# A change to a kernel

A Trainium2 kernel in raw Bass. Each change is traced through the code before it is run; then its result is given, and at the end why.

## The inputs

From the reference program:

~~~python
D_MODEL = 1024
BATCH = 1
SEQ = 256
DEPTH = 2
CHUNK = 64
Q_BLOCK = 2 * CHUNK
N_META = 16
HEAD_DIM = 64
ATT_W = D_MODEL // 2
ATT_HEADS = ATT_W // HEAD_DIM
CONV_W = D_MODEL // 4
CONV_K = 31
POOL_W = D_MODEL // 4
POOL_WINDOWS = (2, 4, 8, 16)
POOL_GROUPS = len(POOL_WINDOWS)
POOL_GROUP_W = POOL_W // POOL_GROUPS
N_BRANCH = 3
IN_W = 3 * ATT_W + ATT_HEADS + 2 * CONV_W + POOL_W + N_BRANCH * D_MODEL
D_FF = ((8 * D_MODEL // 3 + 127) // 128) * 128
N_EXPERTS = 8
TOP_K = 2
D_FF_EXPERT = 7 * D_MODEL // 2
N_DENSE = (DEPTH + 1) // 2
N_MOE = DEPTH // 2
NEG_INF = -1e30
kernel_name = "hybrid_fox_conformer_pool_moe_trunk"
_drawn_inputs = setup_inputs
def setup_inputs(seed: int = 0) -> dict:
    key = jax.random.key(seed)
    ks = iter(jax.random.split(key, 32))
    nrm = lambda shape, s: jax.random.normal(next(ks), shape, jnp.float32) * s
    gain = lambda shape: 1.0 + nrm(shape, 0.02)
    return {
        "x": nrm((BATCH, SEQ, D_MODEL), 1.0),
        "meta": nrm((N_META, D_MODEL), 1.0),
        "norm_mix": gain((DEPTH, D_MODEL)),
        "w_in": nrm((DEPTH, D_MODEL, IN_W), D_MODEL ** -0.5),
        "b_in": nrm((DEPTH, IN_W), 0.02),
        "q_norm": gain((DEPTH, HEAD_DIM)),
        "k_norm": gain((DEPTH, HEAD_DIM)),
        "w_attn_o": nrm((DEPTH, ATT_W, D_MODEL), ATT_W ** -0.5),
        "conv_w": nrm((DEPTH, CONV_K, CONV_W), CONV_K ** -0.5),
        "conv_b": nrm((DEPTH, CONV_W), 0.02),
        "conv_ln_g": gain((DEPTH, CONV_W)),
        "conv_ln_b": nrm((DEPTH, CONV_W), 0.02),
        "w_conv_o": nrm((DEPTH, CONV_W, D_MODEL), CONV_W ** -0.5),
        "pool_w": nrm((DEPTH, POOL_GROUPS, POOL_GROUP_W, POOL_GROUP_W), POOL_GROUP_W ** -0.5),
        "pool_scale": gain((DEPTH, POOL_W)),
        "w_pool_o": nrm((DEPTH, POOL_W, D_MODEL), POOL_W ** -0.5),
        "w_out": nrm((DEPTH, D_MODEL, D_MODEL), D_MODEL ** -0.5),
        "norm_ffn": gain((DEPTH, D_MODEL)),
        "w_ff_gate": nrm((N_DENSE, D_MODEL, D_FF), D_MODEL ** -0.5),
        "w_ff_up": nrm((N_DENSE, D_MODEL, D_FF), D_MODEL ** -0.5),
        "w_ff_down": nrm((N_DENSE, D_FF, D_MODEL), D_FF ** -0.5),
        "w_router": nrm((N_MOE, D_MODEL, N_EXPERTS), D_MODEL ** -0.5),
        "b_router": nrm((N_MOE, N_EXPERTS), 0.01),
        "w_e_gate": nrm((N_MOE, N_EXPERTS, D_MODEL, D_FF_EXPERT), D_MODEL ** -0.5),
        "w_e_up": nrm((N_MOE, N_EXPERTS, D_MODEL, D_FF_EXPERT), D_MODEL ** -0.5),
        "w_e_down": nrm((N_MOE, N_EXPERTS, D_FF_EXPERT, D_MODEL), D_FF_EXPERT ** -0.5),
    }
def setup_inputs(seed=0):
    import zlib
    import numpy as np
    out = dict(_drawn_inputs(seed))
    spreads = {}
    factors = {'q_norm': 4.259,
     'k_norm': 3.847,
     'pool_scale': 2.718,
     'conv_b': 3.209,
     'conv_ln_g': 3.131,
     'conv_ln_b': 4.129,
     'b_router': 2.857}
    for name, (base, spread) in spreads.items():
        noise = np.random.default_rng([zlib.crc32(name.encode()), seed]).standard_normal(out[name].shape)
        drawn = base * np.exp(spread * noise) if base else spread * noise
        out[name] = __import__('jax').numpy.asarray(drawn.astype(out[name].dtype))
    for name, factor in factors.items():
        out[name] = (out[name] * factor).astype(out[name].dtype)
    return out
~~~

## The kernel

This version passes the check below. Parts that the changes do not touch are left out, as marked.

~~~python
from contextlib import ExitStack
import numpy as np
import concourse.bass as bass
from concourse import mybir
# ... lines 5 to 10 stand in the diff
P = 128
BANK = 512
BANKS = 8
def trunk_program(nc, x, meta, norm_mix, w_in, b_in, q_norm, k_norm, w_attn_o, conv_w, conv_b, conv_ln_g,
                  conv_ln_b, w_conv_o, pool_w, pool_scale, w_pool_o, w_out, norm_ffn, w_ff_gate, w_ff_up,
                  w_ff_down, w_router, b_router, w_e_gate, w_e_up, w_e_down, out):
    _, SEQ, D = x.shape
    META = meta.shape[0]
    DEPTH, _, IN_W = w_in.shape
    HD = q_norm.shape[1]
    ATT_W = w_attn_o.shape[1]
    HEADS = ATT_W // HD
    TAPS, CONV_W = conv_w.shape[1:]
    GROUPS, GW = pool_w.shape[1:3]
    POOL_W = GROUPS * GW
    D_FF = w_ff_gate.shape[2]
    EXPERTS, D_FE = w_e_gate.shape[1], w_e_gate.shape[3]
    L = META + SEQ
    assert DEPTH == 2 and SEQ == 2 * P and META == 16 and 2 * HD == P and 2 * GW == P
    KD = D // P
    QT = ATT_W // P
    CT = CONV_W // P
    PT_ = POOL_W // P
    GT = 3 * KD
    FT = D_FF // P
    ET = D_FE // P
# ... lines 37 to 40 left out
    PAD_C = TAPS - 1
    PAD_P = 16
    EPS_RMS, EPS_LN = 1e-6, 1e-5
    NEG = -1e30
# ... lines 45 to 53 stand in the diff
        def cols(w, c0, n):
            return w[:, c0:c0 + n].rearrange("(k p) n -> p k n", p=P), w.shape[0] // P, n
        blocks.append((("conv", l), *cols(w_in[l], COL_CONV, 2 * CONV_W)))
        blocks.append((("pool", l), *cols(w_in[l], COL_POOL, POOL_W)))
        for i, part in enumerate("qkv"):
# ... lines 59 to 66 left out
        if l == 0:
            for i in range(0, FT, 4):
                n = min(4, FT - i) * P
                blocks.append((("ff_gate", i // 4), *cols(w_ff_gate[0], i * P, n)))
                blocks.append((("ff_up", i // 4), *cols(w_ff_up[0], i * P, n)))
            for half in range(2):
                for k in range(0, FT, 8):
# ... lines 74 to 90 stand in the diff
        order.append(("x", kt))
    for l in range(DEPTH):
        order += [("norm", l)] + ([("param", 0), ("param", 1)] if l == 0 else [])
        order += [("conv", l, i) for i in range(2 * CT)] + [("pool", l, i) for i in range(PT_)]
# ... lines 95 to 112 left out
        if l == 0:
            order += [("norm", "ffn")]
            for f in range(FT):
                order += [("ffg", f), ("ffu", f)]
            order += [("ffd", d) for d in range(KD)]
# ... lines 118 to 152 stand in the diff
        vtok = vtok_flat.rearrange("p (j n) -> p j n", j=3)
# ... lines 154 to 178 stand in the diff
        pw = sb("pw", [P, DEPTH, PT_, P])
        wr = sb("wr", [P, KD, EXPERTS])
        wrg = sb("wrg", [P, KD, EXPERTS])
# ... lines 182 to 188 left out
        frow = sb("frow", [HEADS, L])
        qgain = sb("qgain", [P, 2])
# ... lines 191 to 211 stand in the diff
        mx = sb("mx", [P, 2, 8])
        mi = sb("mi", [P, 2, 8], U32)
        mif = sb("mif", [P, 2, 8])
        oh0 = sb("oh0", [P, 2, EXPERTS])
        oh1 = sb("oh1", [P, 2, EXPERTS])
# ... lines 217 to 228 stand in the diff
        zeroed = sem("psum_zeroed")
        pw_zeroed = sem("pool_blocks_zeroed")
# ... lines 231 to 256 left out
        m_ready = sem("mixed_ready")
# ... lines 258 to 266 left out
        routed = sem("routed")
        comb_ready = sem("combine_ready")
# ... lines 269 to 285 stand in the diff
        C_MIX, C_FFN = 0, KD
        C_Q = 2 * KD
        C_K = C_Q + QT
# ... lines 289 to 321 left out
        for half in range(2):
# ... lines 323 to 325 left out
        def wait_used(eng, n):
            name = blocks[n][0]
            if name in down_used_at:
                eng.wait_ge(down_used, down_used_at[name])
# ... lines 330 to 337 stand in the diff
                eng.wait_ge(taken, n - BANKS + 1)
            return psum[n % BANKS]
        def ready_unit(eng, name):
            eng.wait_ge(psum_ready, unit[name] + 1)
            return psum[unit[name] % BANKS]
        def wait_taken(eng, name):
# ... lines 344 to 349 stand in the diff
            return (2, 1, 0) if l == 0 else (2, 1)
        def scored(l, h, n):
            return sum(len(score_tiles(i)) * HEADS for i in range(l)) + len(score_tiles(l)) * h + n
        class Steps:
            def __init__(self, eng, semaphore):
                self.eng, self.semaphore, self.n = eng, semaphore, 0
            def did(self, instruction):
                self.n += 1
                instruction.then_inc(self.semaphore, 1)
                return self.n
            def settle(self, n=None):
                self.eng.wait_ge(self.semaphore, self.n if n is None else n)
        def load_params(eng, l):
# ... lines 363 to 375 left out
            for g in range(GROUPS):
                b = GW * (g % 2)
                eng.dma_start(pw[b:b + GW, l, g // 2, b:b + GW], pool_w[l, g]).then_inc(s_par[l], 16)
        block = ctx.enter_context(nc.Block())
        @block.sync
        def _(sp):
            sp.dma_start(xload, x[0].rearrange("(j p) n -> p j n", p=P)).then_inc(s_x, 16)
            sp.dma_start(mload, meta).then_inc(s_x, 16)
            for n, (name, src, k, cols_) in enumerate(blocks):
                if n >= RING:
                    wait_used(sp, n - RING)
# ... lines 387 to 425 stand in the diff
        @block.gpsimd
        def _(pool):
            steps = Steps(pool, pool_step)
            pool.memset(ident[:, :], 0.0).then_inc(consts, 1)
            pool.memset(ones[:, :], 1.0).then_inc(consts, 1)
            pool.memset(mean_ones[:, :], 1.0 / CONV_W).then_inc(consts, 1)
            pool.memset(tri[:, :, :], 1.0).then_inc(consts, 1)
            pool.memset(upad[:, :, 0:PAD_C], 0.0).then_inc(consts, 1)
            pool.memset(ppad[:, :, 0:PAD_P], 0.0).then_inc(consts, 1)
            pool.iota(iota_i, pattern=[[1, SLOTS]], base=0, channel_multiplier=0).then_inc(consts, 1)
# ... lines 436 to 446 left out
            for l in range(DEPTH):
# ... lines 448 to 460 left out
                for g in range(GROUPS):
                    b, c, w = GW * (g % 2), g // 2, 2 ** (g + 1)
                    total = (psa, psb)[g % 2]
# ... lines 464 to 493 left out
        def _(pe):
# ... lines 495 to 497 left out
            def project(name, w, c0, rhs, kts, t0=0, out_rows=P):
                bank = free_unit(pe, name)
                for kt in range(kts):
                    mm = nc.tensor.matmul(bank[0:out_rows, t0:L], w[:, kt, c0:c0 + P], rhs(kt), start=(kt == 0), stop=(kt == kts - 1))
                mm.then_inc(psum_ready, 1)
            def norm_sum(name, k):
                bank = free_unit(pe, name)
                for kt in range(KD):
                    pe.wait_ge(sq_ready, k * KD + kt + 1)
                    mm = nc.tensor.matmul(bank[:, 0:L], ones[:, :], sq[:, kt, :], start=(kt == 0), stop=(kt == KD - 1))
# ... lines 508 to 511 left out
            for kt in range(KD):
# ... lines 513 to 515 left out
                for j in range(2):
                    tr = nc.tensor.transpose(bank[:, TOK[j + 1][0]:TOK[j + 1][0] + P], xload[:, j, c], ident[:, :])
# ... lines 518 to 523 left out
            for l in range(DEPTH):
# ... lines 525 to 610 left out
                def scores(h):
# ... lines 612 to 615 left out
                    for j in score_tiles(l):
                        a, n = TOK[j]
                        c0, keys = S_COL[j]
                        mm = nc.tensor.matmul(bank[0:n, c0:c0 + keys], qkT[b:b + HD, i, a:a + n], qkT[b:b + HD, QT + i, 0:keys],
# ... lines 620 to 670 left out
                if l == 0:
# ... lines 672 to 680 left out
                    for half in range(2):
                        banks = []
                        for k in range(KB):
# ... lines 684 to 686 left out
                            for d in range(4):
                                if k == 0:
                                    banks.append(free_unit(pe, ("ffd", 4 * half + d)))
                                for kt in range(ks):
# ... lines 691 to 693 left out
                                    mm = nc.tensor.matmul(banks[d][:, 0:L], w[:, kt, d * P:(d + 1) * P], hidden[:, f, :],
# ... lines 695 to 699 left out
            for n in range(4):
                j, half = n // 2, n % 2
                a = TOK[j + 1][0]
                bank = free_unit(pe, ("htok", n))
                for d in range(4):
                    if j == 0:
                        wait_taken(pe, residual(3, 4 * half + d))
                    tr = nc.tensor.transpose(bank[:, d * P:(d + 1) * P], hT[:, 4 * half + d, a:a + P], ident[:, :])
                tr.then_inc(psum_ready, 1)
            bank = free_unit(pe, ("logit",))
            pe.wait_ge(wrg_ready, 1)
            for j in range(2):
                a = TOK[j + 1][0]
                for kt in range(KD):
                    mm = nc.tensor.matmul(bank[:, j * EXPERTS:(j + 1) * EXPERTS], hT[:, kt, a:a + P], wrg[:, kt, :],
                                          start=(kt == 0), stop=(kt == KD - 1))
            mm.then_inc(psum_ready, 1)
# ... lines 717 to 816 stand in the diff
            steps = Steps(act_e, act_step)
            load_params(act_e, 0)
            def root(n):
                wait_taken(act_e, (("norm", 0), ("norm", "ffn"), ("norm", 1))[n])
                a_(rms[:, 0, :], rms[:, 0, :], ACT.Sqrt).then_inc(root_ready, 1)
            def squares(n):
                for kt in range(KD):
                    wait_taken(act_e, residual(n, kt))
                    a_(sq[:, kt, :], hT[:, kt, :], ACT.Square).then_inc(sq_ready, 1)
            for l in range(DEPTH):
# ... lines 827 to 867 left out
                if l == 0:
                    squares(1)
                    root(1)
                    for f in range(FT):
                        bank = ready_unit(act_e, ("ffg", f))
                        if f >= 2:
                            wait_taken(act_e, ("ffu", f - 2))
                        a_(silu[:, f % 2, :], bank[:, 0:L], ACT.Silu).then_inc(silu_ready, 1)
            for j in range(2):
                wait_taken(act_e, ("htok", 2 * j + 1))
                if j > 0:
                    act_e.wait_ge(ss_ready, j)
                a_(tok_sq, hacc[:, j, :], ACT.Square, accum_out=ss[:, j:j + 1]).then_inc(ss_ready, 1)
            act_e.wait_ge(sms_ready, 1)
# ... lines 882 to 896 stand in the diff
            steps = Steps(dve, dve_step)
            freed = [0]
            def frees(name, instruction, count=1):
                assert unit[name] == freed[0], (name, freed[0])
                freed[0] += count
                instruction.then_inc(taken, count)
            v.memset(pw[:, :, :, :].rearrange("p l c n -> p (l c n)"), 0.0).then_inc(pw_zeroed, 1)
            for i in range(BANKS):
                v.memset(psum[i][:, :], 0.0).then_inc(zeroed, 1)
# ... lines 906 to 939 left out
            for l in range(DEPTH):
# ... lines 941 to 948 left out
                last = [0] * CT
# ... lines 950 to 1032 left out
                for h in range(HEADS):
                    bank = ready_unit(dve, ("s", l, h))
                    tiles = score_tiles(l)
# ... lines 1036 to 1052 left out
                    frees(("pt", l, h), v.tensor_copy(pt[:, :], bank[:, 0:3 * P]))
                    bank = ready_unit(dve, ("ptm", l, h))
                    frees(("ptm", l, h), v.tensor_copy(ptm[:, t0:], bank[0:META, t0:L]))
# ... lines 1056 to 1074 left out
            steps.did(v.tensor_tensor(wrg[:, :, :], wr[:, :, :],
                                      par[:, 2 * (DEPTH - 1), C_FFN:C_FFN + KD].unsqueeze(2).broadcast_to([P, KD, EXPERTS]), ALU.mult))
            v.tensor_copy(lg[:, :, :], pos[:, :, 0:8]).then_inc(wrg_ready, 1)
            for n in range(4):
# ... lines 1079 to 1084 stand in the diff
            steps.did(v.reciprocal(srs[:, :], srt[:, :]))
            steps.settle()
            bank = ready_unit(dve, ("logit",))
# ... lines 1088 to 1093 left out
            v.tensor_tensor(gap[:, :], mx[:, :, 1], mx[:, :, 0], ALU.subtract).then_inc(gap_ready, 1)
# ... lines 1095 to 1113 left out
            steps.settle()
            for j in range(2):
                v.scalar_tensor_tensor(comb[:, j, 0:EXPERTS], oh1[:, j, :], pr1[:, j:j + 1], comb[:, j, 0:EXPERTS], ALU.mult, ALU.add)\
# ... lines 1117 to 1163 stand in the diff
def kernel(**inputs):
    import concourse.bacc as bacc
# ... lines 1166 to 1168 left out
    for name in _INS:
        a = np.ascontiguousarray(inputs[name])
        arrays[f"in_{name}"] = a
        args.append(nc.dram_tensor(f"in_{name}", a.shape, mybir.dt.from_np(a.dtype), kind="ExternalInput").ap())
# ... lines 1173 to 1176 left out
~~~

## The check

Each version is built for the chip and then run in the instruction-level simulator with its race detector on. The run must end, and the outputs must be finite and agree with the reference within bounds. A version can fail by a data race, a semaphore race, a deadlock, NaN or inf, wrong values, a read of memory that it has not written, or a refusal by the build. The simulator fills memory that was never written with NaN and refuses most reads of bytes that still belong to an earlier tile.

## Change 1, to the kernel above

~~~diff
--- before.py
+++ after.py
@@ -5,6 +5,7 @@
 ALU = mybir.AluOpType
 ACT = mybir.ActivationFunctionType
 F32 = mybir.dt.float32
+F32R = mybir.dt.float32r
 I32 = mybir.dt.int32
 U32 = mybir.dt.uint32
 AX_X = mybir.AxisListType.X
@@ -45,9 +46,7 @@
     TOK = [(0, META), (META, P), (META + P, P)]
     S_COL = {2: (0, L), 1: (L, META + P), 0: (L + META + P, META)}
     SW = L + META + P + META
-    WIDTHS = (128, 144, 160, 256)
     SLOTS = SEQ
-    assert WIDTHS[-1] == SLOTS
     BW = 4096
     blocks = []
     for l in range(DEPTH):
@@ -74,17 +73,21 @@
                     n = min(8, FT - k)
                     blocks.append((("ff_down", half, k // 8), *cols(w_ff_down[0][k * P:(k + n) * P, :], half * D // 2, D // 2)))
     RING = 5
-    ERING = 7
     index = {b[0]: n for n, b in enumerate(blocks)}
     NB = len(blocks)
+    HB = BW // 2
+    RAW, SPLIT = 7, 3
     FB = ET // 4
-    EB = 3 * FB
-    assert EB % ERING == 0
-    ESEQ = [("g", 0), ("u", 0)]
-    for i in range(1, FB):
-        ESEQ += [("g", i), ("u", i), ("d", i - 1)]
-    ESEQ.append(("d", FB - 1))
+    ESEQ = []
+    for i in range(FB):
+        ESEQ += [(kind, i, h) for kind in "gu" for h in range(2)]
+        ESEQ += [("d", i - 1, h) for h in range(2)] if i else []
+    ESEQ += [("d", FB - 1, h) for h in range(2)]
+    EB = len(ESEQ)
     epos = {b: n for n, b in enumerate(ESEQ)}
+    assert EB % RAW == 0 and EB % SPLIT == 0
+    MAX_JOBS = EXPERTS + 2 * SEQ // (P + 1)
+    TABLE = MAX_JOBS + 1
     order = []
     GATES_F, GATES_H = 5, GT - 2 * HEADS
     for kt in range(KD):
@@ -118,35 +121,23 @@
     order += [("htok", n) for n in range(4)] + [("logit",), ("pos",)]
     unit = {name: n for n, name in enumerate(order)}
     NU = len(order)
-    U_PG, U_H, U_Y, U_O = 4, 5, 5 + ET, 9 + ET
+    F_PG, F_T, F_O = 2, 3, 3 + FB
+    EF = F_O + 4
+    U_PG, U_H, U_T, U_O = 2, 3, 4, 3 + 2 * FB
     EU = U_O + 4
     ctx = ExitStack()
+    mixers = ExitStack()
     with ctx:
         def sb(name, shape, dt=F32):
             return ctx.enter_context(nc.sbuf_tensor(name, shape, dt))
+        def sbm(name, shape, dt=F32):
+            return mixers.enter_context(nc.sbuf_tensor(name, shape, dt))
         def sem(name):
             return ctx.enter_context(nc.semaphore(name))
         psum = [ctx.enter_context(nc.psum_tensor(f"bank{i}", [P, BANK], F32)) for i in range(BANKS)]
         ring = sb("ring", [P, RING, BW])
-        spare = sb("spare", [P, 2 * BW])
-        gates = spare[:, 0:GT * L].rearrange("p (b d t) -> p b d t", b=3, d=KD)
-        hidden = spare[:, 0:FT * L].rearrange("p (f t) -> p f t", f=FT)
-        xload = spare[:, 0:2 * D].rearrange("p (j n) -> p j n", j=2)
-        mload = spare[0:META, 2 * D:3 * D]
         hT = sb("hT", [P, KD, L])
-        hn = sb("hn", [P, KD, L])
-        qkT = sb("qkT", [P, 2 * QT, L])
-        mT = qkT
         vT = sb("vT", [P, QT, L])
-        fbm = sb("fbm", [P, HEADS, SW])
-        sq = fbm[:, :, 0:L]
-        conv_buf = sb("conv_buf", [P, 4 * CT, L])
-        conv_in = conv_buf[:, 0:2 * CT, :]
-        cy = conv_buf[:, 2 * CT:3 * CT, :]
-        csq = conv_buf[:, 3 * CT:4 * CT, :]
-        upad = sb("upad", [P, CT, PAD_C + L])
-        ppad = sb("ppad", [P, PT_, PAD_P + L])
-        poolo = sb("poolo", [P, PT_, L])
         att_buf = sb("att_buf", [P, QT * L + 3 * ATT_W])
         attT = att_buf[:, 0:QT * L].rearrange("p (i t) -> p i t", i=QT)
         vtok_flat = att_buf[:, QT * L:QT * L + 3 * ATT_W]
@@ -154,25 +145,16 @@
         WP = PT_ * (PAD_P + L)
         psa = vtok_flat[:, 0:WP].rearrange("p (c t) -> p c t", c=PT_)
         psb = vtok_flat[:, WP:2 * WP].rearrange("p (c t) -> p c t", c=PT_)
-        sc = sb("sc", [P, 2, SW])
-        pt = sb("pt", [P, 3 * P])
-        ptm = sb("ptm", [META, L])
-        rms = sb("rms", [P, 2, L])
-        rstd = sb("rstd", [P, 2, L])
-        silu = sb("silu", [P, 2, L])
-        silu_flat = silu[:, :, :].rearrange("p a t -> p (a t)")
         ident = sb("ident", [P, P])
         ones = sb("ones", [P, P])
         mean_ones = sb("mean_ones", [P, P])
         head_ones = sb("head_ones", [P, P])
         tri = sb("tri", [P, 3, L])
         strict = tri[:, 1, META - 1:META - 1 + P]
-        iota_i = rms[:, :, :].rearrange("p a t -> p (a t)")[:, 0:SLOTS].bitcast(I32)
         iota_f = sb("iota_f", [P, SLOTS])
         rcnt = sb("rcnt", [P, PT_, PAD_P])
         NA = 2 * KD + 3 * QT + 2 * CT + PT_ + GT + 3 * CT + PT_ + 2
         NT = TAPS * CT
-        rows = silu_flat[:, 0:2 * DEPTH * P].rearrange("p (r n) -> p r n", n=P)
         par = sb("par", [P, 2 * DEPTH, P])
         bf_bc = sb("bf_bc", [P, DEPTH, HEADS])
         wf = sb("wf", [P, DEPTH, KD, HEADS])
@@ -191,21 +173,8 @@
         nmax = sb("nmax", [P, 2, 3])
         rsum = sb("rsum", [P, 2, 3])
         rinv = sb("rinv", [P, 2, 3])
-        def flat(t):
-            return t[:, :, :].rearrange("p a t -> p (a t)")
-        hacc = att_buf[:, 0:2 * D].rearrange("p (j n) -> p j n", j=2)
-        xs = flat(qkT)[:, 0:2 * D].rearrange("p (j n) -> p j n", j=2)
-        gbc = flat(vT)[:, 0:D]
-        xg = hn[:, :, 0:SLOTS]
-        fbm_flat = flat(fbm)
-        yT = fbm_flat[:, 0:KD * SLOTS].rearrange("p (d s) -> p d s", d=KD)
-        psel = fbm_flat[:, KD * SLOTS:(KD + 2) * SLOTS].rearrange("p (j s) -> p j s", j=2)
-        pgat = fbm_flat[:, (KD + 2) * SLOTS:(KD + 4) * SLOTS].rearrange("p (j s) -> p j s", j=2)
-        ytok = flat(hT)[:, 0:2 * D].rearrange("p (s n) -> p s n", s=2)
-        act = flat(conv_buf)[:, 0:8 * SLOTS].rearrange("p (b f s) -> p b f s", b=2, f=4)
-        pgT = flat(tri)[:, 0:2 * SEQ].rearrange("p (s t) -> p s t", s=2)
-        esilu = silu_flat[:, 0:2 * SLOTS].rearrange("p (b s) -> p b s", b=2)
-        tok_sq = fbm_flat[:, 0:D]
+        job_table = sb("job_table", [P, 2, TABLE], I32)
+        n_jobs = sb("n_jobs", [P, 2], I32)
         small = {n: sb(n, [P, 2]) for n in ("ss", "sms", "srt", "srs", "gap", "pexp", "pden", "pr0", "pr1")}
         ss, sms, srt, srs, gap, pexp, pden, pr0, pr1 = (small[n] for n in small)
         lg = sb("lg", [P, 2, 8])
@@ -217,12 +186,62 @@
         comb = sb("comb", [P, 2, 2 * EXPERTS])
         mask = sb("mask", [P, 2, 2 * EXPERTS])
         pos = sb("pos", [P, 2, 2 * EXPERTS])
-        count = sb("count", [P, EXPERTS], I32)
+        spare = sbm("spare", [P, 2 * BW])
+        gates = spare[:, 0:GT * L].rearrange("p (b d t) -> p b d t", b=3, d=KD)
+        hidden = spare[:, 0:FT * L].rearrange("p (f t) -> p f t", f=FT)
+        xload = spare[:, 0:2 * D].rearrange("p (j n) -> p j n", j=2)
+        mload = spare[0:META, 2 * D:3 * D]
+        hn = sbm("hn", [P, KD, L])
+        qkT = sbm("qkT", [P, 2 * QT, L])
+        mT = qkT
+        fbm = sbm("fbm", [P, HEADS, SW])
+        sq = fbm[:, :, 0:L]
+        conv_buf = sbm("conv_buf", [P, 4 * CT, L])
+        conv_in = conv_buf[:, 0:2 * CT, :]
+        cy = conv_buf[:, 2 * CT:3 * CT, :]
+        csq = conv_buf[:, 3 * CT:4 * CT, :]
+        upad = sbm("upad", [P, CT, PAD_C + L])
+        ppad = sbm("ppad", [P, PT_, PAD_P + L])
+        poolo = sbm("poolo", [P, PT_, L])
+        sc = sbm("sc", [P, 2, SW])
+        pt = sbm("pt", [P, 3 * P])
+        ptm = sbm("ptm", [META, L])
+        rms = sbm("rms", [P, 2, L])
+        rstd = sbm("rstd", [P, 2, L])
+        silu = sbm("silu", [P, 2, L])
+        silu_flat = silu[:, :, :].rearrange("p a t -> p (a t)")
+        iota_i = rms[:, :, :].rearrange("p a t -> p (a t)")[:, 0:SLOTS].bitcast(I32)
+        rows = silu_flat[:, 0:2 * DEPTH * P].rearrange("p (r n) -> p r n", n=P)
+        def flat(t):
+            return t[:, :, :].rearrange("p a t -> p (a t)")
+        hacc = att_buf[:, 0:2 * D].rearrange("p (j n) -> p j n", j=2)
+        gbc = flat(vT)[:, 0:D]
+        raw = flat(ring)[:, 0:RAW * HB].rearrange("p (r n) -> p r n", r=RAW)
+        rest = flat(ring)[:, RAW * HB:RING * BW]
+        xs = rest[:, 0:2 * D].rearrange("p (j n) -> p j n", j=2)
+        hid = rest[:, 2 * D:2 * D + BANK]
+        esilu = rest[:, 2 * D + BANK:2 * D + 3 * BANK].rearrange("p (b n) -> p b n", b=2)
+        ytok = rest[:, 2 * D + 3 * BANK:3 * D + 3 * BANK]
+        psel = rest[:, 3 * D + 3 * BANK:3 * D + 3 * BANK + 2 * P].rearrange("p (j s) -> p j s", j=2)
+        pgat = rest[:, 3 * D + 3 * BANK + 2 * P:3 * D + 3 * BANK + 4 * P].rearrange("p (j s) -> p j s", j=2)
+        tok_sq = ytok
+        pgT = flat(tri)[:, 0:SEQ]
+        mixers.close()
+        cum = sb("cum", [P, 4, 2 * EXPERTS])
+        cmp = sb("cmp", [P, TABLE, EXPERTS])
+        jobf = sb("jobf", [P, 2, TABLE])
+        w_hi = sb("w_hi", [P, SPLIT, HB], F32R)
+        w_lo = sb("w_lo", [P, SPLIT, HB], F32R)
+        xg_hi = sb("xg_hi", [P, D], F32R)
+        xg_lo = sb("xg_lo", [P, D], F32R)
+        act_hi = sb("act_hi", [P, BANK], F32R)
+        act_lo = sb("act_lo", [P, BANK], F32R)
         s_x = sem("x_loaded")
         s_par = [sem(f"params_loaded{l}") for l in range(DEPTH)]
         s_out = sem("out_written")
         s_gbc = sem("ffn_gain_loaded")
-        slot_full = [sem(f"slot_full{i}") for i in range(ERING)]
+        slot_full = [sem(f"slot_full{i}") for i in range(RING)]
+        landed = [sem(f"expert_block_landed{i}") for i in range(RAW)]
         psum_ready = sem("psum_ready")
         taken = sem("units_taken")
         down_used = sem("down_block_used")
@@ -269,17 +288,15 @@
         sel_ready = sem("selection_ready")
         e_full = sem("expert_unit_ready")
         e_taken = sem("expert_units_taken")
-        e_down_used = sem("expert_down_used")
-        e_silu = sem("expert_silu_ready")
-        y_ready = sem("expert_out_ready")
-        yT_ready = sem("expert_out_copied")
+        hi_ready = sem("high_part_ready")
+        lo_ready = sem("low_part_ready")
+        split_used = sem("split_block_used")
+        e_scalar = sem("expert_scalar_step")
         N_PAR = [15 + 4, 15 + 4 + 2]
         def tokens_of(l):
             return 0 if l == 0 else META
-        def eslot(b, k):
-            i = b % ERING
-            flat_slot = ring[:, i, :] if i < RING else spare[:, (i - RING) * BW:(i - RING + 1) * BW]
-            return flat_slot.rearrange("p (k n) -> p k n", k=k)
+        def weight_rows(t, b):
+            return t[:, b % SPLIT, :].rearrange("p (k n) -> p k n", k=2 if ESEQ[b][0] == "d" else 4)
         def block_ap(name):
             _, _, k, n = blocks[index[name]]
             return ring[:, index[name] % RING, 0:k * n].rearrange("p (k n) -> p k n", k=k)
@@ -330,8 +347,6 @@
             else:
                 eng.wait_ge(psum_ready, unit[last_unit[name]] + 1)
         last_in_slot = {s: max(n for n in range(NB) if n % RING == s) for s in range(RING)}
-        used_before = {s: sum(n % RING == s for n in range(NB)) for s in range(RING)}
-        used_before.update({s: 0 for s in range(RING, ERING)})
         def free_unit(eng, name):
             n = unit[name]
             if n >= BANKS:
@@ -344,6 +359,14 @@
             eng.wait_ge(taken, unit[name] + 1)
         def wait_etaken(eng, e, u):
             eng.wait_ge(e_taken, e * EU + (u + 2))
+        def wait_split_used(eng, job, b):
+            eng.wait_ge(split_used, job * EB + (b + 1 + SPLIT))
+        A_X, A_Y = 0, 2 + 2 * FB
+        A_SILU = [2] + [2 * i + 1 for i in range(1, FB)]
+        A_TURN = [2 * i + 4 for i in range(FB - 1)] + [1 + 2 * FB]
+        EA = A_Y + 2
+        def wait_scalar(eng, job, n):
+            eng.wait_ge(e_scalar, job * EA + (n + 1))
         def residual(n, kt):
             return (("x", kt), ("out", 0, kt), ("ffd", kt), ("out", 1, kt))[n]
         def score_tiles(l):
@@ -387,39 +410,34 @@
                 dst = ring[:, n % RING, 0:k * cols_].rearrange("p (k n) -> p k n", k=k)
                 sp.dma_start(dst, src).then_inc(slot_full[n % RING], 16)
             def expert_block(e, b):
-                kind, i = ESEQ[b]
+                kind, i, h = ESEQ[b]
                 if kind == "d":
-                    src = w_e_down[0][bass.ds(e, 1), i * BANK:(i + 1) * BANK, :].rearrange("a (k p) n -> p (a k) n", p=P)
+                    r = (2 * i + h) * 2 * P
+                    src = w_e_down[0][bass.ds(e, 1), r:r + 2 * P, :].rearrange("a (k p) n -> p (a k) n", p=P)
                 else:
-                    w = w_e_gate if kind == "g" else w_e_up
-                    src = w[0][bass.ds(e, 1), :, i * BANK:(i + 1) * BANK].rearrange("a (k p) n -> p (a k) n", p=P)
-                sp.dma_start(eslot(b, 4 if kind == "d" else KD), src).then_inc(slot_full[b % ERING], 16)
-            def wait_expert_block(e, b):
-                kind, i = ESEQ[b]
-                if kind == "d" and i == FB - 1:
-                    sp.wait_ge(y_ready, e * 4 + 4)
-                elif kind == "d":
-                    sp.wait_ge(e_down_used, e * (FB - 1) + (i + 1))
-                else:
-                    sp.wait_ge(e_full, e * EU + (U_H + 4 * i + 4))
-            for b in range(ERING):
-                if b < RING:
-                    wait_used(sp, last_in_slot[b])
-                else:
-                    sp.wait_ge(m_ready, DEPTH * KD)
+                    w, r = (w_e_gate if kind == "g" else w_e_up), h * D // 2
+                    src = w[0][bass.ds(e, 1), r:r + D // 2, i * BANK:(i + 1) * BANK].rearrange("a (k p) n -> p (a k) n", p=P)
+                dst = raw[:, b % RAW, :].rearrange("p (k n) -> p k n", k=2 if kind == "d" else 4)
+                sp.dma_start(dst, src).then_inc(landed[b % RAW], 16)
+            for b in range(RAW):
+                wait_used(sp, last_in_slot[b // 2])
                 expert_block(0, b)
-            with sp.Fori(0, EXPERTS - 1) as e:
-                for b in range(ERING, EB):
-                    wait_expert_block(e, b - ERING)
-                    expert_block(e, b)
-                for b in range(ERING):
-                    wait_expert_block(e, b + EB - ERING)
-                    expert_block(e + 1, b)
-            for b in range(ERING, EB):
-                wait_expert_block(EXPERTS - 1, b - ERING)
+            sp.wait_ge(routed, 3)
+            last = sp.value_load(n_jobs[0:1, 1:2], min_val=EXPERTS - 1, max_val=MAX_JOBS - 1)
+            with sp.Fori(0, last) as job:
+                e_up, e_down = (sp.value_load(job_table[0:1, 0, bass.ds(job, 1)], min_val=0, max_val=EXPERTS - 1) for _ in range(2))
+                for b in range(RAW, EB):
+                    sp.wait_ge(lo_ready, job * EB + (b - RAW + 1))
+                    expert_block(e_down if ESEQ[b][0] == "d" else e_up, b)
+                e1 = sp.value_load(job_table[0:1, 0, bass.ds(job + 1, 1)], min_val=0, max_val=EXPERTS - 1)
+                for b in range(RAW):
+                    sp.wait_ge(lo_ready, job * EB + (b + EB - RAW + 1))
+                    expert_block(e1, b)
+            for b in range(RAW, EB):
+                sp.wait_ge(lo_ready, last * EB + (b - RAW + 1))
                 expert_block(EXPERTS - 1, b)
             for n, (j, half) in enumerate((j, half) for j in range(2) for half in range(2)):
-                wait_etaken(sp, EXPERTS - 1, U_O + n)
+                wait_etaken(sp, last, U_O + n)
                 sp.dma_start(out[0, j * P:(j + 1) * P, half * BANK:(half + 1) * BANK],
                              hacc[:, j, half * BANK:(half + 1) * BANK]).then_inc(s_out, 16)
             sp.wait_ge(s_out, 4 * 16)
@@ -717,100 +735,82 @@
             bank = free_unit(pe, ("pos",))
             pe.wait_ge(mask_ready, 2)
             for c, terms in enumerate((((strict, 0),), ((ones[:, :], 0), (strict, 1)), ((ones[:, :], 0), (ones[:, :], 1)))):
+                if c == 2:
+                    mm.then_inc(split_used, SPLIT)
                 for n, (lhs, j) in enumerate(terms):
                     mm = nc.tensor.matmul(bank[:, c * EXPERTS:(c + 1) * EXPERTS], lhs, mask[:, j, 0:EXPERTS],
                                           start=(n == 0), stop=(n == len(terms) - 1))
             mm.then_inc(psum_ready, 1)
-            pe.wait_ge(routed, 2)
+            pe.wait_ge(routed, 3)
             pe.wait_ge(xs_ready, 1)
             pe.wait_ge(taken, NU)
-            def expert(e, width):
-                def unit_bank(u):
-                    if u < 4:
-                        if u == 0:
-                            wait_etaken(pe, e, -1)
-                    else:
-                        wait_etaken(pe, e, u - 4)
-                    return psum[u % 4]
-                def landed(b):
-                    pe.wait_ge(slot_full[b % ERING], e * (16 * (EB // ERING)) + 16 * (used_before[b % ERING] + b // ERING + 1))
-                pe.wait_ge(sel_ready, e * 4 + 4)
-                for u in range(4):
-                    bank = unit_bank(u)
-                    for d in range(2):
-                        kt = 2 * u + d
+            jobs = pe.value_load(n_jobs[0:1, 0:1], min_val=EXPERTS, max_val=MAX_JOBS)
+            def split_matmuls(bank, terms, w_h, w_l, first, last):
+                n, total = 0, 3 * len(terms)
+                for which in range(2):
+                    for x_h, x_l, k, c in terms:
+                        for lhs in ((x_h, x_l), (x_h,))[which]:
+                            w = (w_h, w_l)[which]
+                            mm = nc.tensor.matmul(bank[:, :], lhs, w[:, k, c:c + BANK], start=(first and n == 0), stop=(last and n == total - 1))
+                            n += 1
+                return mm
+            with pe.Fori(0, jobs) as job:
+                def block_split(b):
+                    pe.wait_ge(lo_ready, job * EB + (b + 1))
+                pe.wait_ge(sel_ready, job * 4 + 4)
+                wait_etaken(pe, job, -1)
+                for u in range(2):
+                    bank = psum[4 + u]
+                    for d in range(4):
+                        kt = 4 * u + d
                         for j in range(2):
-                            mm = nc.tensor.matmul(bank[:, d * SLOTS:d * SLOTS + width], xs[:, j, kt * P:(kt + 1) * P],
-                                                  psel[:, j, 0:width], start=(j == 0), stop=(j == 1))
+                            mm = nc.tensor.matmul(bank[:, d * P:(d + 1) * P], xs[:, j, kt * P:(kt + 1) * P],
+                                                  psel[:, j, :], start=(j == 0), stop=(j == 1))
                     mm.then_inc(e_full, 1)
-                bank = unit_bank(U_PG)
-                tiles = [(s, min(P, width - s * P)) for s in range(-(-width // P))]
-                for s, n in tiles:
-                    for j in range(2):
-                        tr = nc.tensor.transpose(bank[0:n, s * SEQ + j * P:s * SEQ + (j + 1) * P], pgat[:, j, s * P:s * P + n], ident[:, :])
+                for j in range(2):
+                    tr = nc.tensor.transpose(psum[3][:, j * P:(j + 1) * P], pgat[:, j, :], ident[:, :])
                 tr.then_inc(e_full, 1)
+                def product(kind, i, bank):
+                    for h in range(2):
+                        b = epos[kind, i, h]
+                        block_split(b)
+                        terms = [(xg_hi[:, k * P:(k + 1) * P], xg_lo[:, k * P:(k + 1) * P], k - 4 * h, 0) for k in range(4 * h, 4 * h + 4)]
+                        split_matmuls(bank, terms, weight_rows(w_hi, b), weight_rows(w_lo, b), h == 0, h == 1).then_inc(split_used, 1)
+                def turn(i):
+                    wait_etaken(pe, job, U_H + 2 * i)
+                    for f in range(4):
+                        tr = nc.tensor.transpose(psum[3][:, f * P:(f + 1) * P], hid[:, f * P:(f + 1) * P], ident[:, :])
+                    tr.then_inc(e_full, 1)
                 def down(i):
-                    b = epos["d", i]
-                    landed(b)
-                    w = eslot(b, 4)
-                    for d in range(KD):
-                        for f in range(4):
-                            if d == 0:
-                                wait_etaken(pe, e, U_H + 4 * i + f)
-                            mm = nc.tensor.matmul(psum[4 + d // 2][:, d % 2 * SLOTS:d % 2 * SLOTS + width],
-                                                  w[:, f, d * P:(d + 1) * P], act[:, i % 2, f, 0:width],
-                                                  start=(i == 0 and f == 0 and d % 2 == 0), stop=(i == FB - 1 and f == 3),
-                                                  skip_group_check=True)
-                        if i == FB - 1 and d % 2 == 1 and d < KD - 1:
-                            mm.then_inc(y_ready, 1)
-                    mm.then_inc(y_ready if i == FB - 1 else e_down_used, 1)
+                    wait_etaken(pe, job, U_T + 2 * i)
+                    for h in range(2):
+                        b = epos["d", i, h]
+                        block_split(b)
+                        for half in range(2):
+                            terms = [(act_hi[:, f * P:(f + 1) * P], act_lo[:, f * P:(f + 1) * P], f - 2 * h, half * BANK)
+                                     for f in range(2 * h, 2 * h + 2)]
+                            mm = split_matmuls(psum[6 + half], terms, weight_rows(w_hi, b), weight_rows(w_lo, b),
+                                               i == 0 and h == 0, i == FB - 1 and h == 1)
+                        mm.then_inc(split_used, 1)
+                wait_etaken(pe, job, 1)
                 for i in range(FB):
-                    bg, bu = epos["g", i], epos["u", i]
-                    landed(bg)
-                    landed(bu)
-                    for f in range(4):
-                        bank = unit_bank(U_H + 4 * i + f)
-                        for col, b in ((0, bg), (SLOTS, bu)):
-                            w = eslot(b, KD)
-                            for kt in range(KD):
-                                if i == 0 and f == 0 and col == 0:
-                                    wait_etaken(pe, e, kt // 2)
-                                mm = nc.tensor.matmul(bank[:, col:col + width], w[:, kt, f * P:(f + 1) * P], xg[:, kt, 0:width],
-                                                      start=(kt == 0), stop=(kt == KD - 1))
-                        mm.then_inc(e_full, 1)
+                    product("g", i, psum[i % 2])
+                    if i > 0:
+                        turn(i - 1)
+                    product("u", i, psum[2])
                     if i > 0:
                         down(i - 1)
+                turn(FB - 1)
                 down(FB - 1)
-                units = [(s, half) for s, n in tiles for half in range(2)]
-                for u, (s, half) in enumerate(units):
-                    n = tiles[s][1]
-                    bank = unit_bank(U_Y + u)
-                    for d in range(4):
-                        if s == 0:
-                            pe.wait_ge(yT_ready, e * 4 + (2 * half + d // 2 + 1))
-                        tr = nc.tensor.transpose(bank[0:n, d * P:(d + 1) * P], yT[:, 4 * half + d, s * P:s * P + n], ident[:, :])
-                    tr.then_inc(e_full, 1 if u < len(units) - 1 else 5 - len(units))
+                wait_etaken(pe, job, U_PG)
                 for u in range(4):
                     j, half = u // 2, u % 2
-                    bank = unit_bank(U_O + u)
                     if u < 2:
-                        wait_etaken(pe, e, U_Y + 2 * (len(tiles) - 1) + half)
-                    for s, n in tiles:
-                        mm = nc.tensor.matmul(bank[:, 0:BANK], pgT[0:n, s, j * P:(j + 1) * P], ytok[0:n, s, half * BANK:(half + 1) * BANK],
-                                              start=(s == 0), stop=(s == len(tiles) - 1))
-                    mm.then_inc(e_full, 1)
-            def by_width(e, tokens, widths):
-                if len(widths) == 1:
-                    expert(e, widths[0])
-                    return
-                with pe.If(tokens <= widths[0]):
-                    expert(e, widths[0])
-                with pe.Else():
-                    by_width(e, tokens, widths[1:])
-                    pe.nop()
-            with pe.Fori(0, EXPERTS) as e:
-                tokens = pe.value_load(count[0:1, bass.ds(e, 1)], min_val=0, max_val=SLOTS)
-                by_width(e, tokens, WIDTHS)
+                        wait_scalar(pe, job, A_Y + half)
+                    else:
+                        wait_etaken(pe, job, U_O + u - 2)
+                    nc.tensor.matmul(psum[4 + u % 2][:, :], pgT[:, j * P:(j + 1) * P], ytok[:, half * BANK:(half + 1) * BANK],
+                                     start=True, stop=True).then_inc(e_full, 1)
         @block.scalar
         def _(act_e):
             a_ = nc.scalar.activation
@@ -882,15 +882,33 @@
             a_(srt[:, :], sms[:, :], ACT.Sqrt).then_inc(srt_ready, 1)
             act_e.wait_ge(gap_ready, 1)
             a_(pexp[:, :], gap[:, :], ACT.Exp).then_inc(pexp_ready, 1)
-            with act_e.Fori(0, EXPERTS) as e:
-                for f in range(ET):
-                    act_e.wait_ge(e_full, e * EU + (U_H + f + 1))
-                    if f >= 2:
-                        wait_etaken(act_e, e, U_H + f - 2)
-                    a_(esilu[:, f % 2, :], psum[(U_H + f) % 4][:, 0:SLOTS], ACT.Silu).then_inc(e_silu, 1)
-                for n in range(4):
-                    act_e.wait_ge(y_ready, e * 4 + (n + 1))
-                    a_(yT[:, 2 * n:2 * n + 2, :], psum[4 + n][:, :].rearrange("p (d s) -> p d s", d=2), ACT.Copy).then_inc(yT_ready, 1)
+            act_e.wait_ge(routed, 3)
+            jobs = act_e.value_load(n_jobs[0:1, 0:1], min_val=EXPERTS, max_val=MAX_JOBS)
+            with act_e.Fori(0, jobs) as job:
+                split = [0]
+                def high_parts(upto):
+                    for b in range(split[0], min(upto + 1, EB)):
+                        act_e.wait_ge(landed[b % RAW], job * (16 * (EB // RAW)) + 16 * (b // RAW + 1))
+                        wait_split_used(act_e, job, b - SPLIT)
+                        a_(w_hi[:, b % SPLIT, :], raw[:, b % RAW, :], ACT.Copy).then_inc(hi_ready, 1)
+                        split[0] = b + 1
+                high_parts(1)
+                for u in range(2):
+                    act_e.wait_ge(e_full, job * EF + (u + 1))
+                    a_(xg_hi[:, u * BANK:(u + 1) * BANK], psum[4 + u][:, :], ACT.Copy).then_inc(e_scalar, 1)
+                for i in range(FB + 1):
+                    if i < FB:
+                        end = epos["g", i, 1]
+                        high_parts(end + 2)
+                        wait_split_used(act_e, job, end)
+                        a_(esilu[:, i % 2, :], psum[i % 2][:, :], ACT.Silu).then_inc(e_scalar, 1)
+                    if i > 0:
+                        act_e.wait_ge(e_full, job * EF + (F_T + i))
+                        a_(act_hi[:, :], psum[3][:, :], ACT.Copy).then_inc(e_scalar, 1)
+                high_parts(EB)
+                for half in range(2):
+                    wait_split_used(act_e, job, EB - 1)
+                    a_(ytok[:, half * BANK:(half + 1) * BANK], psum[6 + half][:, :], ACT.Copy).then_inc(e_scalar, 1)
         @block.vector
         def _(dve):
             v = nc.vector
@@ -1079,6 +1097,8 @@
                 j, half = n // 2, n % 2
                 bank = ready_unit(dve, ("htok", n))
                 frees(("htok", n), v.tensor_copy(hacc[:, j, half * BANK:(half + 1) * BANK], bank[:, :]))
+            for t in (cum, jobf):
+                steps.did(v.memset(t[:, :, :], 0.0))
             dve.wait_ge(ss_ready, 2)
             v.tensor_scalar(sms[:, :], ss[:, :], 1.0 / D, EPS_RMS, ALU.mult, ALU.add).then_inc(sms_ready, 1)
             dve.wait_ge(srt_ready, 1)
@@ -1117,47 +1137,74 @@
                  .then_inc(comb_ready, 1)
             bank = ready_unit(dve, ("pos",))
             v.tensor_copy(pos[:, :, 0:EXPERTS], bank[:, 0:2 * EXPERTS].rearrange("p (j e) -> p j e", j=2)).then_inc(routed, 1)
-            v.tensor_copy(count[:, :], bank[:, 2 * EXPERTS:3 * EXPERTS]).then_inc(routed, 1)
+            steps.did(v.tensor_scalar(cum[:, 0, EXPERTS:], bank[:, 2 * EXPERTS:3 * EXPERTS], float(P), 1.0, ALU.is_gt, ALU.add))
+            for n in range(3):
+                steps.settle()
+                steps.did(v.tensor_tensor(cum[:, n + 1, EXPERTS:], cum[:, n, EXPERTS:], cum[:, n, EXPERTS - 2 ** n:2 * EXPERTS - 2 ** n], ALU.add))
+            steps.settle()
+            v.tensor_copy(n_jobs[:, 0:1], cum[:, 3, 2 * EXPERTS - 1:])
+            v.tensor_scalar(n_jobs[:, 1:2], cum[:, 3, 2 * EXPERTS - 1:], -1.0, None, ALU.add).then_inc(routed, 1)
+            steps.did(v.tensor_tensor(cmp[:, :, :], iota_f[:, 0:TABLE].unsqueeze(2).broadcast_to([P, TABLE, EXPERTS]),
+                                      cum[:, 3, EXPERTS:].unsqueeze(1).broadcast_to([P, TABLE, EXPERTS]), ALU.is_ge))
+            steps.settle()
+            steps.did(v.tensor_reduce(jobf[:, 0, :], cmp[:, :, :], AX_X, ALU.add))
+            steps.settle()
+            steps.did(v.tensor_tensor(jobf[:, 1, 1:], jobf[:, 0, 1:], jobf[:, 0, 0:TABLE - 1], ALU.is_equal))
+            steps.settle()
+            v.tensor_copy(job_table[:, :, :], jobf[:, :, :]).then_inc(routed, 1)
             dve.wait_ge(s_gbc, 16)
             for j in range(2):
                 ins = v.scalar_tensor_tensor(xs[:, j, :], hacc[:, j, :], srs[:, j:j + 1], gbc, ALU.mult, ALU.mult)
                 if j == 0:
                     ins.then_inc(xs_ready, 1)
             frees(("pos",), ins)
-            dve.wait_ge(routed, 2)
+            dve.wait_ge(routed, 3)
             dve.wait_ge(comb_ready, 2)
             assert freed[0] == NU
-            def select(e):
+            def select(e, part):
                 for dst, src in ((psel, mask), (pgat, comb)):
                     for j in range(2):
-                        v.tensor_scalar(dst[:, j, :], iota_f[:, :], pos[:, j, bass.ds(e, 1)], src[:, j, bass.ds(e, 1)],
+                        v.tensor_scalar(dst[:, j, :], iota_f[:, bass.ds(part * P, P)], pos[:, j, bass.ds(e, 1)], src[:, j, bass.ds(e, 1)],
                                         ALU.is_equal, ALU.mult).then_inc(sel_ready, 1)
-            select(0)
+            select(0, 0)
             v.tensor_copy(lg[:, :, :], pos[:, :, 0:8]).then_inc(e_taken, 1)
-            with dve.Fori(0, EXPERTS) as e:
-                def unit_ready(u):
-                    dve.wait_ge(e_full, e * EU + (u + 1))
-                    return psum[u % 4]
+            jobs = dve.value_load(n_jobs[0:1, 0:1], min_val=EXPERTS, max_val=MAX_JOBS)
+            with dve.Fori(0, jobs) as job:
+                split = [0]
+                def low_parts(upto):
+                    for b in range(split[0], min(upto + 1, EB)):
+                        dve.wait_ge(hi_ready, job * EB + (b + 1))
+                        v.tensor_tensor(w_lo[:, b % SPLIT, :], raw[:, b % RAW, :], w_hi[:, b % SPLIT, :].bitcast(F32),
+                                        ALU.subtract).then_inc(lo_ready, 1)
+                        split[0] = b + 1
+                def unit_ready(n):
+                    dve.wait_ge(e_full, job * EF + (n + 1))
+                low_parts(0)
+                for u in range(2):
+                    wait_scalar(dve, job, A_X + u)
+                    c = slice(u * BANK, (u + 1) * BANK)
+                    v.tensor_tensor(xg_lo[:, c], psum[4 + u][:, :], xg_hi[:, c].bitcast(F32), ALU.subtract).then_inc(e_taken, 1)
+                unit_ready(F_PG)
+                v.tensor_copy(pgT, psum[3][:, 0:SEQ]).then_inc(e_taken, 1)
+                for i in range(FB + 1):
+                    if i > 0:
+                        if i < FB:
+                            low_parts(epos["g", i, 1] + 2)
+                        wait_scalar(dve, job, A_TURN[i - 1])
+                        v.tensor_tensor(act_lo[:, :], psum[3][:, :], act_hi[:, :].bitcast(F32), ALU.subtract).then_inc(e_taken, 1)
+                    if i < FB:
+                        end = epos["u", i, 1]
+                        low_parts(end + 2)
+                        wait_split_used(dve, job, end)
+                        wait_scalar(dve, job, A_SILU[i])
+                        v.tensor_tensor(hid, psum[2][:, :], esilu[:, i % 2, :], ALU.mult).then_inc(e_taken, 1)
+                e = dve.value_load(job_table[0:1, 0, bass.ds(job + 1, 1)], min_val=0, max_val=EXPERTS)
+                part = dve.value_load(job_table[0:1, 1, bass.ds(job + 1, 1)], min_val=0, max_val=1)
+                select(e, part)
                 for u in range(4):
-                    bank = unit_ready(u)
-                    v.tensor_copy(xg[:, 2 * u:2 * u + 2, :], bank[:, :].rearrange("p (d s) -> p d s", d=2)).then_inc(e_taken, 1)
-                bank = unit_ready(U_PG)
-                v.tensor_copy(pgT[:, :, :], bank[:, :].rearrange("p (s t) -> p s t", s=2)).then_inc(e_taken, 1)
-                for f in range(ET):
-                    if f % 4 == 0 and f >= 8:
-                        dve.wait_ge(e_down_used, e * (FB - 1) + (f // 4 - 1))
-                    bank = unit_ready(U_H + f)
-                    dve.wait_ge(e_silu, e * ET + (f + 1))
-                    v.tensor_tensor(act[:, f // 4 % 2, f % 4, :], bank[:, SLOTS:2 * SLOTS], esilu[:, f % 2, :], ALU.mult).then_inc(e_taken, 1)
-                    if f == ET - 8:
-                        select(e + 1)
-                for u in range(4):
-                    bank = unit_ready(U_Y + u)
-                    v.tensor_copy(ytok[:, u // 2, u % 2 * BANK:(u % 2 + 1) * BANK], bank[:, :]).then_inc(e_taken, 1)
-                for u in range(4):
-                    bank = unit_ready(U_O + u)
+                    unit_ready(F_O + u)
                     h = hacc[:, u // 2, u % 2 * BANK:(u % 2 + 1) * BANK]
-                    v.tensor_tensor(h, bank[:, :], h, ALU.add).then_inc(e_taken, 1)
+                    v.tensor_tensor(h, psum[4 + u % 2][:, :], h, ALU.add).then_inc(e_taken, 1)
 _INS = ["x", "meta", "norm_mix", "w_in", "b_in", "q_norm", "k_norm", "w_attn_o", "conv_w", "conv_b", "conv_ln_g",
         "conv_ln_b", "w_conv_o", "pool_w", "pool_scale", "w_pool_o", "w_out", "norm_ffn", "w_ff_gate", "w_ff_up",
         "w_ff_down", "w_router", "b_router", "w_e_gate", "w_e_up", "w_e_down"]
~~~

### Trace

1. The diff in order, no verdicts.
   - Constants: `F32R`; `WIDTHS` and `ERING` go; `HB`=2048, `RAW`=7, `SPLIT`=3; `ESEQ` now holds half blocks; `MAX_JOBS`, `TABLE`.
   - Unit numbering: `F_*` for `e_full`, `U_*` for `e_taken`.
   - SBUF: mixer tensors go to a `mixers` stack, closed before `cum`, `cmp`, `jobf`, `w_hi/lo`, `xg_hi/lo`, `act_hi/lo` are placed. `raw` and `rest` alias `ring`.
   - Semaphores: `landed`, `hi_ready`, `lo_ready`, `split_used`, `e_scalar`.
   - sync: expert blocks stream into `raw`, over a job count read at run time.
   - PE: job loop, split matmuls in banks 0 to 2, 6 and 7.
   - scalar: high parts, silu, turned activations, `ytok`.
   - vector: job table, low parts, `hid`, selection, accumulation into `hacc`.

2. Constants. D_FF_EXPERT = 3584, so ET = 28 and FB = 7. ESEQ has 4 entries for i=0, 6 for each of i=1..6, and 2 more: EB = 42, divisible by 7 and 3. Positions: g0 0,1; u0 2,3; g1 4,5; u1 6,7; d0 8,9; g2 10,11; ...; g6 34,35; u6 36,37; d5 38,39; d6 40,41. MAX_JOBS = 8 + 512//129 = 11 and TABLE = 12, so index `job + 1` is at most 11 and stays inside.

3. Space. The new overlay is 256+384+96+49152+8192+4096 = 62176 bytes. The mixers it replaces begin with `spare` 32768, `hn` 8704, `qkT` 8704 and `fbm` 13824, 64000 together, so it ends inside `fbm`. `rest` has 20480-14336 = 6144 floats, and `pgat` ends at 3072+1536+512 = 5120. Both fit.

4. Do the overlay's first writes collide with old readers? The `cum` memset follows the four htok copies, which wait on `psum_ready` from PE transposes issued after every residual product. MATMULs complete in program order, as the Trainium skill's TensorE page says, so the PE's reads of `spare`, `mT` and `sq` precede it. ACT's first `w_hi` write follows `act_e.wait_ge(routed, 3)`, later still. Most mixer lines are left out, but nothing printed opposes this.

5. Job table. `cum` row 0 is zero in columns 0..7 from the memset, and 1 or 2 per expert above. Three shifted adds of 1, 2, 4 give inclusive sums, each behind `steps.settle()`. `jobf[:, 0, s]` counts the experts whose sum is at most s, which is the expert of job s. At s = jobs it is 8, allowed by DVE's `max_val=EXPERTS`; SP never reads that entry. `routed` receives three increments, and all readers wait for 3.

6. Counters per job. `e_full`: 2+1+7+4 = 14 = EF. `e_taken`: 2+1+14+4 = 21 = EU, seeded with 1. `split_used`: 28 from products, 14 from downs, 42 in all, seeded with 3 by the c==1 matmul. `e_scalar`: 2 + 7 + 7 + 2 = 18 = EA. All balance.

7. Slot reuse. SP refills raw slot b%7 after `lo_ready >= job*EB + (b - RAW + 1)`. DVE's low part b-7 follows `hi_ready`, so ACT has read the slot too. `w_hi` slot b%3 waits for use of b-3; `w_lo` inherits that through `hi_ready`. PSUM bank 2 before `product("u", i)` is covered by `turn(i-1)` waiting for hid(i-1), and bank 3 before `turn(i)` by `down(i-1)` waiting for act_lo(i-1). These orders hold.

8. Can ACT, DVE and PE block each other in the first trips of job 0? ACT: hi 0,1; xg_hi; at i=0 `high_parts(3)`, where hi 3 needs use of block 0. PE's g0 needs lo 1 (the count for block 0) and xg_lo, both supplied. Silu 0. At i=1, `high_parts(7)`: hi 7 needs use of block 4, whose low part is in DVE's `low_parts(5)`. Silu 1, then ACT waits for `turn(0)`, which needs hid 0. DVE supplies it after use of block 3 and silu 0. No cycle here.

9. Middle trip. PE's `down(0)` needs blocks 8 and 9. ACT makes hi 8,9 at the head of i=2, `high_parts(11 + 2)`, after act_hi 0. DVE asks for them in i=1 with `low_parts(9)`, and PE reaches `down(0)` after u1. So the down blocks of step i-1 get their high parts at the head of ACT's *next* trip, before that trip's wait for a turn. Hi 11 needs use of 8, which needs act_lo 0, already made by then. This still advances.

10. Last trips: who makes hi 38 and 39 (d5)? At ACT's i=6, `end = epos["g", i, 1]` = 35 and `high_parts(37)` stops at u6. ACT then does silu 6, waits for `turn(5)`, and writes act_hi 5. At i=7 the branch `if i < FB:` is skipped, so no `high_parts` runs. The next instruction is `act_e.wait_ge(e_full, job * EF + (F_T + i))` = 3+7 = 10, the increment of `turn(6)`. `high_parts(EB)`, which makes 38..41, is placed after the loop.

11. What does `turn(6)` need? PE's i=6 runs g6, `turn(5)`, u6, `down(5)`, and only then the trailing `turn(FB - 1)`. `down(5)` calls `block_split(38)`: `lo_ready >= 39`. DVE makes lo 38 only after `dve.wait_ge(hi_ready, job * EB + (b + 1))` = 39, and hi 38 is behind ACT's wait. The cycle is ACT hi 38 <- turn(6) <- down(5) <- lo 38 <- hi 38.

12. Could another path break it? `turn(6)` also needs hid 6, which DVE writes after `low_parts(39)` at i=6, itself waiting for hi 38: a second edge into the same cycle. Only ACT increments `hi_ready`, and exactly 38 have been issued in job 0 (b = 0..37). DMA timing plays no part: the landed blocks 38..41 simply sit in `raw`. The block holds on every schedule.

13. Remaining places, briefly. The operands of the split products are both float32r, and the outputs are whole 512-column F32 banks. `pgT` and `ytok` are written before their reads by counts. The builder's acceptance of dynamic loop bounds is not decided by printed lines.

14. Weighing: the cycle is certain in the first job and comes before any expert output reaches `hacc`. No race or missing write was found on the way there. The forecast is that the run stops with ACT waiting for `e_full` 10, PE for `lo_ready` 39, DVE for `hi_ready` 39, and SP for `lo_ready` behind them.

Verdict before the run: it deadlocks (chance of passing: 4 in 100).

### Result

The version deadlocked.

~~~text
DeadlockException: Deadlock detected!
simulate(): machine quiescent with 31 timeline(s) still parked — deadlock:
  core 0 I-3961: parked on SemWait { wait: SyncWait { sync_type: semaphore, id: 164, ant_name: Some("low_part_ready"), wait_mode: sem_ge_reg, wait_value: None, wait_reg: Some("PE_tmp_3958") }, receive_overhead_ns: 29 }
  core 0 I-4730: parked on SemWait { wait: SyncWait { sync_type: semaphore, id: 161, ant_name: Some("expert_unit_ready"), wait_mode: sem_ge_reg, wait_value: None, wait_reg: Some("Activation_tmp_4727") }, receive_overhead_ns: 8 }
  core 0 I-482: parked on SemWait { wait: SyncWait { sync_type: semaphore, id: 164, ant_name: Some("low_part_ready"), wait_mode: sem_ge_reg, wait_value: None, wait_reg: Some("SP_tmp_479") }, receive_overhead_ns: 0 }
  core 0 I-6257: parked on SemW
~~~

## Trying a fix

Steps 10 and 11 found it: PE and SP are parked on `low_part_ready`, Activation on `expert_unit_ready`; their counts are unprinted and the fourth entry is cut. The same slip stands in DVE: its last call is `low_parts(39)`, so low parts 40 and 41 are never made.

~~~diff
--- before.py
+++ after.py
@@ -904,7 +904,8 @@
                         a_(esilu[:, i % 2, :], psum[i % 2][:, :], ACT.Silu).then_inc(e_scalar, 1)
                     if i > 0:
+                        if i == FB:
+                            high_parts(EB)
                         act_e.wait_ge(e_full, job * EF + (F_T + i))
                         a_(act_hi[:, :], psum[3][:, :], ACT.Copy).then_inc(e_scalar, 1)
-                high_parts(EB)
                 for half in range(2):
                     wait_split_used(act_e, job, EB - 1)
@@ -1189,6 +1190,5 @@
                 for i in range(FB + 1):
                     if i > 0:
-                        if i < FB:
-                            low_parts(epos["g", i, 1] + 2)
+                        low_parts(epos["g", i, 1] + 2 if i < FB else EB)
                         wait_scalar(dve, job, A_TURN[i - 1])
                         v.tensor_tensor(act_lo[:, :], psum[3][:, :], act_hi[:, :].bitcast(F32), ALU.subtract).then_inc(e_taken, 1)
~~~

High parts 38 to 41 now precede the wait for `turn(6)`. The tightest, 41, needs use of block 38, hence low part 38 and act_lo 5, both free of `turn(6)`. DVE makes low parts 40 and 41 after hid 6, so each job raises `hi_ready` and `lo_ready` by 42, as SP expects. No count or space total changes. The remaining risk is a hidden fault in later code that has never run: dynamic selection, float32r accuracy or races across jobs. Chance of passing: 77 in 100.

The patched version passed the check.

The passing run confirms that the calls patched together let every job finish within bounds, without a reported race; the patched version was not run on a chip. It cures both faults. No edit ran alone; by the code, the removed call is redundant once `high_parts(EB)` stands before the wait, and the other two edits are each needed. The text before the run says that no count changes; that is wrong for `lo_ready`, whose increments per job go from 40 to 42. By program order, activation parts 6 now come after weight parts 40 and 41. No further place shows the slip.

## Why change 1 failed

The rule, from the code, is that each engine meets its waits in program order, so a part must be made before any wait that depends on its use. A second rule covers the low parts: the producer's last call must reach block `EB - 1`, since each job's waits count 42. Before the change no ACT or DVE step stood between a landed weight block and PE, which waited on `slot_full` itself. The Trainium skill's hang page lists unsatisfiable semaphore waits as a hang cause, so a chip would hang too (not run).

The trace in hindsight. The forecast was right, by the real cause: steps 10 and 11 decided it, and step 12 rightly added the edge through `hid` 6. Step 6 is incomplete: it balances four semaphores but leaves out `hi_ready` and `lo_ready`. The printed code issues 42 high parts and only 40 low parts per job, so the trace missed a second hang, which the patched version removes. Step 13's open matter, the run-time loop bounds, is settled by the passing run. DVE's `hi_ready` 39 in step 14 is not in the printed part of the message.

To carry over. Where a change runs one engine's production of blocks ahead inside a pipelined loop, trace the drain trip: each block must be produced before the wait that depends on its use, and each stage's call limits must reach the last block.
